# A change to a kernel

A Trainium2 kernel in Tile for eight cores. Each change is traced through the code before it is run; then its result is given, and at the end why.

## The inputs

From the reference program:

~~~python
D_MODEL = 2048
BATCH = 1
SEQ = 512
DEPTH = 1
HG_HEADS = 8
HG_HEAD_DIM = 128
HG_WIDTH = HG_HEADS * HG_HEAD_DIM
ML_HEADS = 4
ML_QK_DIM = 128
ML_V_DIM = 256
ML_QK_WIDTH = ML_HEADS * ML_QK_DIM
ML_V_WIDTH = ML_HEADS * ML_V_DIM
ML_CONV = 4
CHUNK = 64
D_FF = 5632
FFN_CONV = 3
EPS = 1e-6
SPLIT_SIZES = (HG_WIDTH, HG_WIDTH, HG_WIDTH, HG_WIDTH, 2 * ML_QK_WIDTH, ML_V_WIDTH, ML_V_WIDTH, ML_HEADS, ML_HEADS, D_MODEL, D_MODEL)
IN_WIDTH = sum(SPLIT_SIZES)
FG_OFFSET = sum(SPLIT_SIZES[:8])
kernel_name = "hybrid_hgrn2_mlstm_convffn_block"
_drawn_inputs = setup_float32
def setup_float32(seed: int = 0) -> dict:
    key = jax.random.key(0)
    ks = jax.random.split(key, 24)
    f32 = jnp.float32
    def nrm(k, shape, scale):
        return jax.random.normal(k, shape, f32) * scale
    def gains(k, shape):
        return 1.0 + nrm(k, shape, 0.05)
    b_in = nrm(ks[6], (DEPTH, IN_WIDTH), 0.02)
    b_in = b_in.at[:, FG_OFFSET:FG_OFFSET + ML_HEADS].add(jnp.linspace(3.0, 6.0, ML_HEADS, dtype=f32))
    return {
        "x": nrm(ks[0], (BATCH, SEQ, D_MODEL), 1.0),
        "norm_mix_pre": gains(ks[1], (DEPTH, D_MODEL)),
        "norm_mix_post": gains(ks[2], (DEPTH, D_MODEL)),
        "norm_ffn_pre": gains(ks[3], (DEPTH, D_MODEL)),
        "norm_ffn_post": gains(ks[4], (DEPTH, D_MODEL)),
        "w_in": nrm(ks[5], (DEPTH, D_MODEL, IN_WIDTH), D_MODEL ** -0.5),
        "b_in": b_in,
        "hg_lb_logits": nrm(ks[7], (DEPTH + 1, HG_WIDTH), 0.1),
        "hg_norm": gains(ks[8], (DEPTH, HG_WIDTH)),
        "ml_conv_w": nrm(ks[9], (DEPTH, ML_CONV, 2 * ML_QK_WIDTH), ML_CONV ** -0.5),
        "ml_conv_b": nrm(ks[10], (DEPTH, 2 * ML_QK_WIDTH), 0.02),
        "ml_norm": gains(ks[11], (DEPTH, ML_V_WIDTH)),
        "w_up_a": nrm(ks[12], (DEPTH, HG_WIDTH, D_MODEL), HG_WIDTH ** -0.5),
        "w_up_b": nrm(ks[13], (DEPTH, ML_V_WIDTH, D_MODEL), ML_V_WIDTH ** -0.5),
        "w_out": nrm(ks[14], (DEPTH, D_MODEL, D_MODEL), D_MODEL ** -0.5),
        "ffn_w_gate": nrm(ks[15], (DEPTH, D_MODEL, D_FF), D_MODEL ** -0.5),
        "ffn_w_up": nrm(ks[16], (DEPTH, D_MODEL, D_FF), D_MODEL ** -0.5),
        "ffn_conv_w": nrm(ks[17], (DEPTH, FFN_CONV, D_FF), FFN_CONV ** -0.5),
        "ffn_conv_b": nrm(ks[18], (DEPTH, D_FF), 0.02),
        "ffn_w_down": nrm(ks[19], (DEPTH, D_FF, D_MODEL), D_FF ** -0.5),
    }
def setup_float32(seed=0):
    import zlib
    import numpy as np
    out = dict(_drawn_inputs(seed))
    spreads = {}
    factors = {'hg_lb_logits': 6.629, 'ml_conv_b': 6.63, 'ffn_conv_b': 4.901}
    for name, (base, spread) in spreads.items():
        noise = np.random.default_rng([zlib.crc32(name.encode()), seed]).standard_normal(out[name].shape)
        drawn = base * np.exp(spread * noise) if base else spread * noise
        out[name] = __import__('jax').numpy.asarray(drawn.astype(out[name].dtype))
    for name, factor in factors.items():
        out[name] = (out[name] * factor).astype(out[name].dtype)
    return out
def setup_inputs():
    return {k: jnp.asarray(v).astype(jnp.bfloat16) for k, v in setup_float32(0).items()}
~~~

## The kernel

This version passes the check below. Parts that the changes do not touch are left out, as marked.

~~~python
import numpy as np
from concourse import bass, mybir
BF = mybir.dt.bfloat16
F32 = mybir.dt.float32
ALU = mybir.AluOpType
ACT = mybir.ActivationFunctionType
AX = mybir.AxisListType
ALL = ("core_a", "core_b", "hbm")
EPS = 1e-6
D = 2048
T = 512
H = 256
K1 = 1024
def input_shard_spec():
    return {
        "norm_mix_post": (None, ALL),
        "norm_ffn_pre": (None, ALL),
        "norm_ffn_post": (None, ALL),
        "hg_lb_logits": (None, ALL),
        "hg_norm": (None, ALL),
        "ml_norm": (None, ALL),
        "w_up_a": (None, None, ALL),
# ... lines 23 to 30 left out
def _tables():
    i = np.arange(128)
    le = (i[:, None] <= i[None, :])
    maskbig = np.where(le, 0.0, 1e4)
    hgmask = (le & (i[:, None] // 64 == i[None, :] // 64)).astype(np.float64)
    sel = np.zeros((8, 16))
    for r in range(8):
        sel[r, 0:8] = (np.arange(8) // 2 == r // 2)
        sel[r, 8:12] = (np.arange(4) == r // 2)
        sel[r, 12:16] = (np.arange(4) == r // 2)
    big = np.concatenate([le.astype(np.float64), maskbig, hgmask], axis=1)
    return np.eye(128, dtype=np.float32), big.astype(np.float32), sel.astype(np.float32)
def kernel(tc, ins, outs):
    nc = tc.nc
    V, S, PE, G, SP = nc.vector, nc.scalar, nc.tensor, nc.gpsimd, nc.sync
# ... lines 46 to 49 left out
    sel_d = nc.inline_tensor(sel_np, name="tab_sel")
    x_d = ins["x"][0]
    win = ins["w_in"][0].rearrange("(k p) n -> p k n", p=128)
    bin_ = ins["b_in"][0]
    GROUPS = [list(range(8))]
    with (
        tc.sbuf_pool(name="P", bufs=1) as P,
        tc.sbuf_pool(name="C", bufs=1) as C,
        tc.psum_pool(name="ps", bufs=4) as PS,
        tc.manual_schedule(),
    ):
        def at(off_k, shape, dt, name):
            return P.tile(shape, dt, name=name, offset=int(off_k * K1))
        def region(lo, hi):
            pos = [lo * K1]
            def alloc(shape, dt, name):
                n = int(np.prod(shape[1:])) * (4 if dt == F32 else 2)
                t = P.tile(shape, dt, name=name, offset=int(pos[0]))
                pos[0] += -(-n // 32) * 32
                assert pos[0] <= hi * K1, name
                return t
            return alloc
        xt = [at(4 * j, [128, D], BF, f"x{j}") for j in range(4)]
        Wiv = at(16, [128, 16, 264], BF, "Wiv")
        Wqk = at(24.5, [128, 16, 128], BF, "Wqk")
        Wf = at(28.5, [128, 16, 128], BF, "Wf")
        Wq = at(32.5, [128, 16, 128], BF, "Wq")
        Wga = at(40, [128, 16, 256], BF, "Wga")
        Wog = at(48, [128, 16, 256], BF, "Wog")
        Wgb = at(56, [128, 16, 256], BF, "Wgb")
        hT = at(64, [128, 2, 16, H], BF, "hT")
        qkrec = at(80, [128, 8, T], BF, "qkrec")
        Wfu = at(88.5, [128, 16, 640], BF, "Wfu")
        yrec = at(111, [128, 8, 2, T], BF, "yrec")
        Wua = at(127, [128, 8, 256], BF, "Wua")
        Wub = at(131, [128, 8, 256], BF, "Wub")
        mrec = at(135, [128, 8, 2, T], BF, "mrec")
        u_a = at(160, [128, 8, 2, H], BF, "u_a")
        junk = at(152, [128, D], BF, "junk")
        xo = at(108.5, [128, 4, 256], BF, "xo")
        sgf = at(152, [128, T], F32, "sgf")
        kk = at(154, [128, T], F32, "kk")
        expb = at(168, [128, T], F32, "expb")
        Mbc = at(170, [128, T], F32, "Mbc")
        Dt = at(172, [128, 4, 128], F32, "Dt")
        hn = at(174, [128, 4, 128], F32, "hn")
        bcum = at(170, [128, T], F32, "bcum")
        expn = at(158, [128, T], F32, "expn")
        RX = region(0, 16)
        RU = region(176, 190.6)
        RV = region(36.5, 40)
        ident_f = C.tile([128, 128], F32, name="ident_f")
        big = C.tile([128, 384], F32, name="big")
        tri, maskbig = big[:, 0:128], big[:, 128:256]
        ident = C.tile([128, 128], BF, name="ident")
        ones_bf = C.tile([128, 128], BF, name="ones_bf")
        hgmask = C.tile([128, 128], mybir.dt.uint16, name="hgmask")
        ones_f = C.tile([128, 128], F32, name="ones_f")
        mhalf = C.tile([128, 8], F32, name="mhalf")
        epsc = C.tile([128, 1], F32, name="epsc")
        sel = C.tile([128, 16], F32, name="sel")
        prow1 = C.tile([38, 128], BF, name="prow1")
        prowf = at(172, [4, 704], BF, "prowf")
        pf = C.tile([128, 80], F32, name="pf")
        bivb = C.tile([128, 520], BF, name="bivb")
        g3b = C.tile([128, 256], BF, name="g3b")
        ld = lambda dst, src: SP.dma_start(out=dst, in_=src)
        XS = 1280
        for j in range(2):
            ld(xt[j][:, 0:XS], x_d[j * 128:(j + 1) * 128, 0:XS])
            ld(xt[j][:, XS:], x_d[j * 128:(j + 1) * 128, XS:])
        b1 = ins["b_in"][0:1, :]
        pid = SP.partition_id()
        head = pid // 2
        qkoff = (pid // 2) * 128 + (pid % 2) * 512
        paced = []
        hold = []
        uop = []
        def big_ld(dst, src, depth=2):
            i = SP.dma_start(out=dst, in_=src)
            for o in paced[-depth:][:1] * (len(paced) >= depth) + hold:
                tc.add_manual_dep(i.ins, o.ins.name,
                                  mybir.DependencyInfo(mybir.DependencyClass.Sync, mybir.DependencyReason.DATA))
            hold.clear()
            paced.append(i)
        wcol = lambda dst, off, n: ld(dst, win[:, :, bass.ds(off, n)])
        kview = lambda n, lo, hi: ins[n][0].rearrange("(k p) n -> p k n", p=128)[:, :, lo:hi]
        S.dma_start(out=ident_f[:], in_=id_d[:, :])
        S.dma_start(out=prow1[0:16, :], in_=ins["norm_mix_pre"][0].rearrange("(k p) -> k p", p=128))
        for c in range(0, 16, 4):
            ld(Wga[:, c:c + 4, :], win[:, c:c + 4, bass.ds(pid * 256 + 7176, 256)])
        ld(xt[2][:], x_d[256:384, :])
        ld(xt[3][:], x_d[384:512, :])
        bg = bin_[7176:11272].rearrange("(m r p) -> m r p", m=2, p=128)
        for m in range(2):
            ld(prow1[22 + 2 * m:24 + 2 * m, :], bg[m, bass.ds(pid * 2, 2), :])
        ld(prow1[20:21, :], b1[:, bass.ds(qkoff + 4096, 128)])
        ld(prow1[21:22, :], ins["ml_conv_b"][0:1, bass.ds(qkoff, 128)])
        ld(prow1[26:30, :], ins["ml_conv_w"][0][:, bass.ds(qkoff, 128)])
        b4 = bin_[0:4096].rearrange("(m h p) -> m h p", m=4, p=128)
        ld(prow1[16:20, :], b4[:, bass.ds(pid, 1), :].rearrange("m o p -> m (o p)"))
        wcol(Wqk[:], qkoff + 4096, 128)
        ld(prow1[30:32, :], ins["hg_lb_logits"][:, :])
        ld(prow1[32:33, :], ins["hg_norm"][:, :])
        ld(prow1[33:34, :], ins["ml_norm"][:, :])
        ld(prow1[34:36, :], ins["norm_mix_post"][0].rearrange("(b p) -> b p", p=128))
        ld(prow1[36:38, :], ins["norm_ffn_pre"][0].rearrange("(b p) -> b p", p=128))
        wcol(Wf[:], pid * 128 + 1024, 128)
        ld(prowf[0:3, :], ins["ffn_conv_w"][0])
        ld(prowf[3:4, :], ins["ffn_conv_b"][0:1, :])
        ld(bivb[:, 0:128], b1[:, bass.ds(pid * 128 + 2048, 128)].broadcast_to([128, 128]))
        wcol(Wiv[:, :, 0:128], pid * 128 + 2048, 128)
        ld(bivb[:, 128:256], b1[:, bass.ds(pid * 128 + 5120, 128)].broadcast_to([128, 128]))
        ld(bivb[:, 256:264], b1[:, 7168:7176].broadcast_to([128, 8]))
        ld(Wiv[:, :, 256:264], win[:, :, 7168:7176])
        wcol(Wiv[:, :, 128:256], pid * 128 + 5120, 128)
        wcol(Wq[:], pid * 128, 128)
        ld(sel[:], sel_d[bass.ds(pid, 1), :].broadcast_to([128, 16]))
        ld(big[:], big_d[:, :])
        wcol(Wog[:, :, 0:128], pid * 128 + 6144, 128)
        ld(bivb[:, 264:392], b1[:, bass.ds(pid * 128 + 6144, 128)].broadcast_to([128, 128]))
        ld(bivb[:, 392:520], b1[:, bass.ds(pid * 128 + 3072, 128)].broadcast_to([128, 128]))
        wcol(Wog[:, :, 128:256], pid * 128 + 3072, 128)
        ld(xo[:], x_d.rearrange("(j p) d -> p j d", p=128)[:, :, bass.ds(pid * 256, 256)])
        ld(g3b[:], ins["norm_ffn_post"][0:1, :].broadcast_to([128, 256]))
        V.memset(ones_bf[:], 1.0)
        V.memset(ones_f[:], 1.0)
        V.memset(mhalf[:], -0.5)
        V.memset(epsc[:], EPS)
        V.tensor_copy(ident[:], ident_f[:])
        def rsq(dst, src, n, scale):
            V.tensor_scalar(dst, src, scale, EPS, ALU.mult, ALU.add)
            G.tensor_tensor(out=dst, in0=dst, in1=mhalf[:, 0:n], op=ALU.pow)
        nsem = [0]
        def send(cc, dst, src):
            sem = cc.sems[nsem[0]]
            nsem[0] += 1
            inc = cc.remote_dma_broadcast_einops(dst, src, remote_sem=sem, repeat="R p f -> S p R f")
            cc.wait_inc(sem, inc, acquire=[dst])
        hsl = [slice(0, H), slice(H, T)]
        ssr = [C.tile([128, 8, 2], F32, name=f"ssr{i}") for i in range(2)]
        strec = [C.tile([128, 8, 6], F32, name=f"strec{i}") for i in range(2)]
        hqb = C.tile([128, 1], F32, name="hqb")
        ssx = C.tile([128, 4], F32, name="ssx")
        sga = C.tile([128, 2, T], BF, name="sga")
        sgb = C.tile([128, 2, T], BF, name="sgb")
        xoT = C.tile([128, 2, T], BF, name="xoT")
        uu = [u_a, None]
        W1 = region(0, 16)
        def mm16(p, W, c0, n0, n1, k0=0, k1=16):
            for k in range(k0, k1):
                if n1 - n0 == T:
                    PE.matmul(p[:].rearrange("p (h t) -> p h t", h=2), W[:, k, c0:c0 + 128], hT[:, :, k, :],
                              start=(k == 0), stop=(k == 15))
                else:
                    PE.matmul(p[:], W[:, k, c0:c0 + 128], hT[:, n0 // H, k, :], start=(k == 0), stop=(k == 15))
        def h_tok(j, k):
            return hT[:, j // 2, k, (j % 2) * 128:(j % 2) * 128 + 128]
        def proj(W, c0, n0, n1, tag="mm"):
            p = PS.tile([128, n1 - n0], F32, name="pp", tag=tag)
            mm16(p, W, c0, n0, n1)
            return p
        def gate_half(W, dst, col, hh, blocks):
            for b in blocks:
                p = proj(W, b * 128, hh * H, (hh + 1) * H)
                S.activation(dst[:, b, hsl[hh]], p[:], ACT.Sigmoid, bias=pf[:, col + b:col + b + 1])
        qab = {}
        def up_part(hh, b):
            sl = hsl[hh]
            qa = PS.tile([128, H], F32, name="qa", tag="mm")
            for r in range(8):
                PE.matmul(qa[:], Wua[:, r, b * 128:(b + 1) * 128], yrec[:, r, 0, sl], start=(r == 0), stop=(r == 7))
            qb = PS.tile([128, H], F32, name="qb", tag="mm")
            for r in range(8):
                PE.matmul(qb[:], Wub[:, r, b * 128:(b + 1) * 128], yrec[:, r, 1, sl], start=(r == 0), stop=(r == 7))
            qab[hh, b] = qa, qb
        def up_merge(cc, hh, b):
            sl = hsl[hh]
            qa, qb = qab[hh, b]
            i = 2 * hh + b
            V.tensor_tensor(m1[b][:], qa[:], sga[:, b, sl], ALU.mult)
            V.tensor_tensor(m2[b][:], qb[:], sgb[:, b, sl], ALU.mult)
            V.tensor_tensor(mg[i][:], m1[b][:], m2[b][:], ALU.add)
            send(cc, mrec[:, :, b, sl], mg[i][:])
        def wout_half(cc, hh, blocks=(0, 1)):
            sl = hsl[hh]
            for b in blocks:
                p = PS.tile([128, H], F32, name="pmo", tag="mm")
                for i in range(16):
                    bb, r = i // 8, i % 8
                    PE.matmul(p[:], Wout[:, 2 * r + bb, b * 128:(b + 1) * 128], mrec[:, r, bb, sl],
                              start=(i == 0), stop=(i == 15))
                g1c = pf[:, 34 + b:35 + b]
                V.tensor_scalar(mo1[:, b, sl], p[:], g1c, None, ALU.mult)
                S.activation(sqs[b][:, 0, :], p[:], ACT.Square)
                V.tensor_tensor(sqs[b][:, 1, :], mo1[:, b, sl], xoT[:, b, sl], ALU.mult)
                V.tensor_tensor(sqs[b][:, 2, :], mo1[:, b, sl], mo1[:, b, sl], ALU.mult)
        def wout_stats(cc, hh):
            pst = PS.tile([128, 6], F32, name="pst", tag="ra", bufs=2)
            for jj in range(2):
                for s in (0, 2, 1):
                    for b in range(2):
                        PE.matmul(pst[:, jj * 3 + s:jj * 3 + s + 1], sqs[b][:, s, jj * 128:(jj + 1) * 128],
                                  ones_bf[:, 0:1], start=(b == 0), stop=(b == 1))
            V.tensor_copy(stt[hh][:], pst[:])
            send(cc, strec[hh][:], stt[hh][:])
        def stats(hh):
            h2 = slice(2 * hh, 2 * hh + 2)
            V.tensor_reduce(st6[:], strec[hh][:].rearrange("p r s -> p s r"), AX.X, ALU.add)
            s3 = st6[:].rearrange("p (j s) -> p j s", s=3)
            rsq(r1[:, h2], s3[:, :, 0], 2, 1.0 / D)
            diags(r1, dg1, hh)
            bcast(dg1, r1b, hh)
            V.tensor_tensor(t2[:], s3[:, :, 2], r1[:, h2], ALU.mult)
            V.scalar_tensor_tensor(t2[:], s3[:, :, 1], 2.0, t2[:], ALU.mult, ALU.add)
            V.tensor_tensor(t2[:], t2[:], r1[:, h2], ALU.mult)
            V.tensor_tensor(t2[:], t2[:], ssx[:, h2], ALU.add)
            rsq(r2[:, h2], t2[:], 2, 1.0 / D)
        def diags(rc, dg, hh):
            for jj in range(2):
                c = rc[:, 2 * hh + jj:2 * hh + jj + 1]
                V.tensor_scalar(dg[jj][:], ident_f[:], c, None, ALU.mult)
                if len(dg) == 4:
                    V.scalar_tensor_tensor(dg[2 + jj][:], ident_f[:], c, dg[jj][:], ALU.mult, ALU.subtract)
        def bcast(dg, rb, hh):
            pb = PS.tile([128, 2, 128], F32, name="pb", tag="ra", bufs=2)
            n = len(dg)
            for jj in range(2):
                for i in range(jj, n, 2):
                    PE.matmul(pb[:, jj, :], ones_bf[:], dg[i][:], start=(i == jj), stop=(i >= n - 2))
            S.copy(rb[:, hsl[hh]], pb[:].rearrange("p j t -> p (j t)"))
        def make_u(cc, hh):
            sl = hsl[hh]
            for b in range(2):
                V.tensor_tensor(x2T[:, b, sl], mo1[:, b, sl], r1b[:, sl], ALU.mult)
                V.tensor_tensor(x2T[:, b, sl], x2T[:, b, sl], xoT[:, b, sl], ALU.add)
                uop.append(V.tensor_scalar(us[hh][:, b, :], x2T[:, b, sl], pf[:, 36 + b:37 + b], None, ALU.mult))
                send(cc, uu[hh][:, :, b, :], us[hh][:, b, :])
        with tc.collective(
            replica_groups=GROUPS,
            shared_outs=[qkrec[:], yrec[:], mrec[:], ssr[0][:], ssr[1][:], u_a[:], strec[0][:]],
            sems=15,
        ) as cc:
            warm = PS.tile([128, 128], F32, name="warm", tag="ro", bufs=2)
            def keep_warm(n):
                for _ in range(n):
                    PE.matmul(warm[:], ones_bf[:], ones_bf[:], start=True, stop=True)
            ssp = C.tile([128, 8], F32, name="ssp")
            sspd = C.tile([128, 2], F32, name="sspd")
            rx = C.tile([128, 4], F32, name="rx")
            diag = [C.tile([128, 128], BF, name=f"diag{j}") for j in range(4)]
            dg1 = diag[0:2]
            cj = lambda t, j: t[:, j:j + 1]
            def xss(j, n=1152):
                S.activation(junk[:, 0:n], xt[j][:, 0:n], ACT.Square, accum_out=cj(ssp, 2 * j))
                V.scalar_tensor_tensor(junk[:, n:], xt[j][:, n:], 1.0, xt[j][:, n:], ALU.mult, ALU.mult,
                                       accum_out=cj(ssp, 2 * j + 1))
            def xrs(j):
                V.tensor_scalar(sspd[:], ssp[:, 2 * j:2 * j + 2], 1.0 / D, EPS, ALU.mult, ALU.add, accum_out=cj(rx, j))
                G.tensor_tensor(out=cj(rx, j), in0=cj(rx, j), in1=mhalf[:, 0:1], op=ALU.pow)
            def xdiag(j):
                V.tensor_scalar(diag[j][:], ident[:], cj(rx, j), None, ALU.mult)
            rbx = at(151, [128, T], BF, "rbx")
            def xev(dst, src, k, eng):
                if eng == "a":
                    S.activation(dst, src, ACT.Copy, scale=pf[:, k:k + 1])
                else:
                    V.tensor_scalar(dst, src, pf[:, k:k + 1], None, ALU.mult)
            def xtr0(k):
                pt = PS.tile([128, H], BF, name="pt", tag=("ra", "ro")[k % 2], bufs=2)
                for j in range(2):
                    PE.transpose(pt[:, j * 128:(j + 1) * 128], xt[j][:, k * 128:(k + 1) * 128], ident[:])
                xev(hT[:, 0, k, :], pt[:], k, "va"[k % 2])
            def xtr1(j, i):
                pt = PS.tile([128, 2, 128], BF, name="pt", tag=("ra", "ro")[i % 2], bufs=2)
                for c in range(2):
                    k = 2 * i + c
                    PE.transpose(pt[:, c, :], xt[j][:, k * 128:(k + 1) * 128], ident[:])
                for c in range(2):
                    xev(h_tok(j, 2 * i + c), pt[:, c, :], 2 * i + c, "vavvavva"[i])
            def xrb(hh):
                pb = PS.tile([128, H], F32, name="pb", tag="ra", bufs=2)
                for jj in range(2):
                    PE.matmul(pb[:, jj * 128:(jj + 1) * 128], ones_bf[:], diag[2 * hh + jj][:], start=True, stop=True)
                V.tensor_copy(rbx[:, hsl[hh]], pb[:])
            def hscale(hh, c):
                v = hT[:, hh, 4 * c:4 * c + 4, :]
                V.tensor_tensor(v, v, rbx[:, hsl[hh]].rearrange("p (o t) -> p o t", o=1).broadcast_to([128, 4, H]), ALU.mult)
            def ga_evac(p, b, hh):
                V.tensor_tensor(p[:], p[:], rbx[:, hsl[hh]], ALU.mult)
                S.activation(sga[:, b, hsl[hh]], p[:], ACT.Sigmoid, bias=pf[:, 22 + b:23 + b])
            keep_warm(30)
            xss(0, XS)
            pfp = PS.tile([128, 72], BF, name="pfp", tag="ro", bufs=2)
            PE.transpose(pfp[:, 0:16], prow1[0:16, :], ident[0:16, 0:16])
            V.tensor_copy(pf[:, 0:16], pfp[:, 0:16])
            keep_warm(6)
            pga = [PS.tile([128, H], F32, name="pga", tag="mm") for _ in range(2)]
            LAG = 8
            for k in range(16 + LAG):
                if k < 16:
                    xtr0(k)
                if k >= LAG:
                    q = k - LAG
                    for b in range(2):
                        mm16(pga[b], Wga, b * 128, 0, H, q, q + 1)
                if k == 12:
                    xrs(0)
                    xss(1, XS)
                    xrs(1)
                if k == 15:
                    xdiag(0)
                    xdiag(1)
                if k == LAG + 10:
                    xrb(0)
                    hscale(0, 0)
                    hscale(0, 1)
            for i in range(8):
                xtr1(2, i)
            hscale(0, 2)
            hscale(0, 3)
            xss(2)
            xrs(2)
            pfp2 = PS.tile([128, 72], BF, name="pfp2", tag="ro", bufs=2)
            PE.transpose(pfp2[:, 0:38], prow1[:], ident[0:38, 0:38])
            V.tensor_copy(pf[:, 16:38], pfp2[:, 16:38])
            xdiag(2)
            pgb0 = PS.tile([128, H], F32, name="pga", tag="mm")
            for i in range(10):
                if i < 8:
                    xtr1(3, i)
                if i >= 2:
                    mm16(pgb0, Wga, 0, H, T, 2 * i - 4, 2 * i - 2)
            xss(3)
            xrs(3)
            xdiag(3)
            for b in range(2):
                ga_evac(pga[b], b, 0)
            pqk = PS.tile([128, T], F32, name="pqk", tag="mm")
            for k in range(16):
                PE.matmul(pqk[:, 0:H], Wqk[:, k, :], hT[:, 0, k, :], start=(k == 0), stop=(k == 15))
                if k == 8:
                    xrb(1)
            for c in range(4):
                hscale(1, c)
            ga_evac(pgb0, 0, 1)
            sspv = ssp[:].rearrange("p (j s) -> p j s", s=2)
            V.tensor_tensor(ssx[:], sspv[:, :, 0], sspv[:, :, 1], ALU.add)
            V.tensor_tensor(pf[:, 38:40], pf[:, 34:36], pf[:, 36:38], ALU.mult)
            V.tensor_scalar(hqb[:], pf[:, 16:17], 0.5, None, ALU.mult)
            uq = RX([128, 3 + T], BF, "uq")
            acq = RX([128, T], F32, "acq")
            sgc = RX([128, T], BF, "sgc")
            qk1 = RX([128, T], BF, "qk1")
            qkT = RX([128, 2, T], BF, "qkT")
            G.memset(uq[:, 0:3], 0.0)
            reset = RU([128, T], BF, "reset")
# ... lines 407 to 419 left out
            S.activation(uq[:, 3:], p[:], ACT.Identity, bias=pf[:, 20:21])
            V.tensor_scalar(acq[:], uq[:, 3:], pf[:, 29:30], pf[:, 21:22], ALU.mult, ALU.add)
            for j in range(3):
                V.scalar_tensor_tensor(acq[:], uq[:, j:j + T], pf[:, 26 + j:27 + j], acq[:], ALU.mult, ALU.add)
            S.activation(sgc[:], acq[:], ACT.Sigmoid)
            V.tensor_tensor(qk1[:], acq[:], sgc[:], ALU.mult)
            send(cc, qkrec[:], qk1[:])
            SP.dma_start(out=qkT[:], in_=qkrec[:, bass.ds(head * 2, 2), :])
            big_ld(Wgb[:], win[:, :, bass.ds(pid * 256 + 9224, 256)])
            big_ld(Wua[:], kview("w_up_a", 0, 256))
            big_ld(Wub[:], kview("w_up_b", 0, 256))
            qT, kT = qkT[:, 0, :], qkT[:, 1, :]
            lbc = C.tile([128, 3], F32, name="lbc")
            dl = C.tile([128, 1], F32, name="dl")
# ... lines 434 to 437 left out
            g8 = C.tile([128, 4, 8], F32, name="g8")
            gt = C.tile([128, 4, 2], F32, name="gt")
# ... lines 440 to 445 left out
            def iv_mm(j, k0=0, k1=16):
                if k0 == 0:
                    piv[j] = PS.tile([128, 264], F32, name="piv", tag="mm")
                p = piv[j]
                for k in range(k0, k1):
                    PE.matmul(p[:], h_tok(j, k), Wiv[:, k, :], start=(k == 0), stop=(k == 15))
            def iv_evac(j):
                V.tensor_tensor(iv[:, j, 0:256], piv[j][:, 0:256], bivb[:, 0:256], ALU.add)
            def g8_evac(j):
                V.tensor_tensor(g8[:, j, :], piv[j][:, 256:264], bivb[:, 256:264], ALU.add)
            p = proj(Wf, 0, 0, T)
            S.activation(sgf[:], p[:], ACT.Sigmoid, bias=pf[:, 17:18])
            V.tensor_scalar(kk[:], sgf[:], lbc[:, 2:3], lbc[:, 1:2], ALU.mult, ALU.add)
            S.activation(sgf[:], sgf[:], ACT.Ln, scale=lbc[:, 1:2], bias=lbc[:, 0:1])
            V.tensor_tensor_scan(bcum[:], reset[:], sgf[:], 0.0, ALU.mult, ALU.add)
            S.activation(expn[:], bcum[:], ACT.Exp, scale=-1.0)
            S.activation(expb[:], bcum[:], ACT.Exp)
            iv_mm(0)
            pff = PS.tile([128, 24], BF, name="pff", tag="ro", bufs=2)
            for i in range(6):
                w = 128 if i < 5 else 64
                PE.transpose(pff[0:w, 4 * i:4 * i + 4], prowf[:, i * 128:i * 128 + w], ident[0:4, 0:4])
            g8_evac(0)
            iv_evac(0)
# ... lines 470 to 473 left out
            V.tensor_tensor(ke[:], ki[:].rearrange("p (n c) -> p n c", c=64),
                            ebv[:, :, 63:64].broadcast_to([128, 8, 64]), ALU.mult)
            V.tensor_copy(hgmask[:], big[:, 256:384])
            g8_evac(1)
            iv_evac(1)
            g1 = C.tile([128, 4], F32, name="g1")
            lnw = C.tile([128, 1], F32, name="lnw")
            ebase = C.tile([128, 4], F32, name="ebase")
# ... lines 482 to 490 left out
            pk = PS.tile([128, 4, 128], BF, name="pk", tag="ro", bufs=2)
            for i in range(4):
                PE.transpose(pk[:, i, :], kef[:, i * 128:(i + 1) * 128], ident[:])
            S.copy(kz[0:64, :, 0, :], pk[0:64])
            S.copy(kz[64:128, :, 1, :], pk[64:128])
            iv_mm(3, 7, 16)
            g8_evac(3)
            lf = C.tile([128, 4], F32, name="lf")
            lfc = C.tile([128, 5], F32, name="lfc")
            V.memset(lfc[:, 0:1], 0.0)
            Bc = C.tile([128, 4], F32, name="Bc")
            ac = C.tile([128, 4], F32, name="ac")
            em = C.tile([128, 4], F32, name="em")
            lnc = C.tile([128, 1], F32, name="lnc")
            V.memset(lnc[:], 0.5 * float(np.log(128.0)))
            V.tensor_tensor(g8[:], g8[:], sel[:, 8:16].rearrange("p (o h) -> p o h", o=1).broadcast_to([128, 4, 8]),
                            ALU.mult)
            V.tensor_reduce(gt[:], g8[:].rearrange("p j (g h) -> p j g h", h=4), AX.X, ALU.add)
            igv, fgv = gt[:, :, 0], gt[:, :, 1]
            V.scalar_tensor_tensor(g1[:], fgv, -1.0, fgv, ALU.mult, ALU.min)
            G.tensor_tensor(out=g1[:], in0=ebase[:], in1=g1[:], op=ALU.pow)
            S.activation(g1[:], g1[:], ACT.Ln, bias=ones_f[:, 0:1])
            iv_evac(3)
            pq = PS.tile([128, T], F32, name="pq", tag="mm")
            mm16(pq, Wq, 0, 0, T, 0, 4)
            pkv = [PS.tile([128, 4, 128], F32, name=f"pkv{i}", tag=("ro", "ra")[i], bufs=2) for i in range(2)]
            def kv_mm(n):
                PE.matmul(pkv[n // 4][:, n % 4, :], kz[:, n // 2, n % 2, :], iv[:, n // 2, 0:128], start=True, stop=True)
            Sb = RU([128, 7, 128], BF, "Sb")
            Sf = RU([128, 2, 128], F32, "Sf")
            def state(n):
                p = pkv[n // 4][:, n % 4, :]
                if n == 0:
                    V.tensor_copy(Sf[:, 1, :], p)
                else:
                    V.scalar_tensor_tensor(Sf[:, (n + 1) % 2, :], Sf[:, n % 2, :], ebv[:, n, 63:64], p,
                                           ALU.mult, ALU.add)
                G.tensor_copy(Sb[:, n, :], Sf[:, (n + 1) % 2, :])
            pog = []
            og_at = [0, 0]
            def og(n):
                for _ in range(n):
                    j, k = og_at
                    if j == 4:
                        return
                    if k == 0:
                        pog.append(PS.tile([128, 256], F32, name="pog", tag="mm"))
                    PE.matmul(pog[j][:], h_tok(j, k), Wog[:, k, :], start=(k == 0), stop=(k == 15))
                    og_at[1] += 1
                    if og_at[1] == 16:
                        og_at[0], og_at[1] = j + 1, 0
            ogs = RU([128, 4, 256], BF, "ogs")
            th = P.tile([128, 4, 256], BF, name="th", offset=1056)
            def og_evac(j):
                V.tensor_tensor(ogs[:, j, :], pog[j][:], bivb[:, 264:520], ALU.add)
                S.activation(th[:, j, :], ogs[:, j, :], ACT.Tanh, scale=0.5)
            for n in range(7):
                kv_mm(n)
            mm16(pq, Wq, 0, 0, T, 4, 8)
            state(0)
            state(1)
            V.scalar_tensor_tensor(lf[:], fgv, 0.0, g1[:], ALU.min, ALU.subtract)
            V.tensor_tensor_scan(lfc[:, 1:5], ones_f[:, 0:4], lf[:], 0.0, ALU.mult, ALU.add)
            pB = PS.tile([128, 4], F32, name="pB", tag="ro", bufs=2)
            PE.matmul(pB[:], tri, lf[:], start=True, stop=False)
            PE.matmul(pB[:], ones_f[:], lfc[:, 0:4], start=False, stop=True)
            for n in range(2, 4):
                state(n)
            V.tensor_tensor(ac[:], igv, pB[:], ALU.subtract)
            V.tensor_copy(Bc[:], pB[:])
            for n in range(4, 7):
                state(n)
            mm16(pq, Wq, 0, 0, T, 8, 12)
            pa = PS.tile([128, T], F32, name="pa", tag="ra", bufs=2)
            for j in range(4):
                PE.matmul(pa[:, j * 128:(j + 1) * 128], ac[:, j:j + 1].broadcast_to([128, 128]), ident_f[:],
                          start=True, stop=True)
            V.tensor_tensor_scan(Mbc[:], ones_f[:, 0:1].broadcast_to([128, T]), pa[:], 0.0, ALU.mult, ALU.max)
            mm16(pq, Wq, 0, 0, T, 12, 16)
            Wfg = at(16, [128, 16, 640], BF, "Wfg")
            def wf_ld(W, n, e):
                for c in range(0, 16, 4):
                    big_ld(W[:, c:c + 4, e], kview(n, 0, 640)[:, c:c + 4, e])
            wfg2 = lambda: wf_ld(Wfg, "ffn_w_gate", slice(256, 640))
            wf_ld(Wfu, "ffn_w_up", slice(0, 256))
            wf_ld(Wfg, "ffn_w_gate", slice(0, 256))
            wf_ld(Wfu, "ffn_w_up", slice(256, 640))
            S.activation(thq[:], pq[:], ACT.Tanh, scale=0.5, bias=hqb[:])
            psT = PS.tile([128, 4, 128], F32, name="psT", tag="ro", bufs=2)
            for j in range(4):
                sl = slice(j * 128, (j + 1) * 128)
                PE.matmul(psT[:, j, :], kT[:, sl], qT[:, sl], start=True, stop=True)
            pk2 = PS.tile([128, 3, 128], BF, name="pk2", tag="ro", bufs=2)
            for j in range(3):
                PE.transpose(pk2[:, j, :], kT[:, j * 128:(j + 1) * 128], ident[:])
            ss4 = C.tile([128, 4], F32, name="ss4")
            jk = RX([128, 128], BF, "jk")
            po = {}
            def hg_out(hh):
                po[hh] = p = PS.tile([128, 2, 128], F32, name="po", tag="ra", bufs=2)
                for jj in range(2):
                    j = 2 * hh + jj
                    PE.matmul(p[:, jj, :], at_sb[:, j, :], iv[:, j, 0:128], start=True, stop=False)
                    if j:
                        PE.matmul(p[:, jj, :], qz[:, j, 0, :], Sb[:, 2 * j - 1, :], start=False, stop=False)
                    PE.matmul(p[:, jj, :], qz[:, j, 1, :], Sb[:, 2 * j, :], start=False, stop=True)
                for jj in range(2):
                    S.activation(jk[:], p[:, jj, :], ACT.Square, accum_out=ss4[:, 2 * hh + jj:2 * hh + jj + 1])
            Db = RU([128, 4, 128], BF, "Db")
            gb = RV([128, 3, 128], BF, "gb")
# ... lines 601 to 605 left out
            e5 = C.tile([128, 5], F32, name="e5")
            Mend = Mbc[:].rearrange("p (j t) -> p j t", t=128)[:, :, 127]
            def dts(hh):
                for j in (2 * hh, 2 * hh + 1):
                    Mj = Mbc[:, j * 128:(j + 1) * 128]
                    V.scalar_tensor_tensor(Dt[:, j, :], Mj, ac[:, j:j + 1], maskbig, ALU.subtract, ALU.max)
                S.activation(Db[:, 2 * hh:2 * hh + 2, :], Dt[:, 2 * hh:2 * hh + 2, :], ACT.Exp, scale=-1.0)
            def pms(hh):
                h2 = slice(2 * hh, 2 * hh + 2)
                V.tensor_tensor(Pm[:, h2, :], psT[:, h2, :], Db[:, h2, :], ALU.mult)
            def gbe(j):
                S.activation(gb[:, j, :], Mbc[:, 128 * j + 128:128 * j + 256], ACT.Exp, scale=-1.0,
                             bias=Mbc[:, 128 * j + 127:128 * j + 128])
# ... lines 619 to 625 left out
            qe = RX([128, T], BF, "qe")
            V.scalar_tensor_tensor(qe[:], pq[:], pf[:, 16:17], expb[:], ALU.add, ALU.mult)
            pms(0)
            V.tensor_tensor(qp[:, 0, :], qT[:, 128:256], gb[:, 0, :], ALU.mult)
# ... lines 630 to 633 left out
            pc = PS.tile([128, 3, 129], F32, name="pc", tag="mm")
# ... lines 635 to 638 left out
            pM = PS.tile([128, 4], F32, name="pM", tag="ro", bufs=2)
# ... lines 640 to 644 left out
            pat = PS.tile([128, 4, 128], F32, name="pat", tag="ra", bufs=2)
# ... lines 646 to 655 left out
            SQ = 0.5 * 128.0 ** -0.5
            ssl = C.tile([128, 4], F32, name="ssl")
            den = C.tile([128, 4], F32, name="den")
            rden = C.tile([128, 4], F32, name="rden")
            sst = C.tile([128, 8, 2], F32, name="sst")
            ssum = C.tile([128, 2], F32, name="ssum")
            rdb = C.tile([128, 4], F32, name="rdb")
            rda = C.tile([128, 4], F32, name="rda")
            ybt = P.tile([128, 4, 128], BF, name="ybt", offset=3104)
            yg = RX([128, 4, 128], BF, "yg")
            ya = P.tile([128, T], BF, name="ya", offset=4128)
            yb = RX([128, T], BF, "yb")
            dga = [P.tile([128, 128], BF, name=f"dga{j}", offset=int(K1 * (168 + j / 4))) for j in range(4)]
            dgb = [P.tile([128, 128], BF, name=f"dgb{j}", offset=int(K1 * (169 + j / 4))) for j in range(4)]
            pns = {}
            def ml_mm(hh):
                pns[hh] = pn = PS.tile([128, 2, 129], F32, name="pn", tag="mm")
                for j in (2 * hh, 2 * hh + 1):
                    jj = j - 2 * hh
                    PE.matmul(pn[:, jj, :], Pm[:, j, :], iv[:, j, 128:257], start=True, stop=(j == 0))
                    if j:
                        PE.matmul(pn[:, jj, :], qp[:, j - 1, :], Cb[:, j - 1, :], start=False, stop=True)
            def ml_out(hh):
                pn = pns[hh]
                h2 = slice(2 * hh, 2 * hh + 2)
                V.scalar_tensor_tensor(den[:, h2], pn[:, :, 128], -1.0, em[:, h2], ALU.mult, ALU.max)
                V.tensor_tensor(den[:, h2], den[:, h2], pn[:, :, 128], ALU.max)
                V.reciprocal(rden[:, h2], den[:, h2])
                for j in (2 * hh, 2 * hh + 1):
                    V.tensor_scalar(hn[:, j, :], pn[:, j - 2 * hh, 0:128], rden[:, j:j + 1], None, ALU.mult)
                    S.activation(jk[:], hn[:, j, :], ACT.Square, accum_out=ssl[:, j:j + 1])
                send(cc, ssr[hh][:], ssl[:, h2])
            def hg_norm(hh):
                h2 = slice(2 * hh, 2 * hh + 2)
                rsq(rda[:, h2], ss4[:, h2], 2, SQ * SQ / 128)
                V.scalar_tensor_tensor(ogs[:, h2, 128:256], th[:, h2, 128:256], 1.0, ogs[:, h2, 128:256], ALU.add, ALU.mult)
                V.tensor_tensor(yg[:, h2, :], po[hh][:], ogs[:, h2, 128:256], ALU.mult)
                for j in (2 * hh, 2 * hh + 1):
                    V.tensor_scalar(dga[j][:], ident[:], rda[:, j:j + 1], None, ALU.mult)
            def ml_norm(hh):
                h2 = slice(2 * hh, 2 * hh + 2)
                V.scalar_tensor_tensor(ybt[:, h2, :], th[:, h2, 0:128], 1.0, hn[:, h2, :], ALU.add, ALU.mult)
                V.tensor_tensor(sst[:], ssr[hh][:], sel[:, 0:8].rearrange("p (r o) -> p r o", o=1).broadcast_to([128, 8, 2]),
                                ALU.mult)
                V.tensor_reduce(ssum[:], sst[:].rearrange("p r s -> p s r"), AX.X, ALU.add)
                rsq(rdb[:, h2], ssum[:], 2, 1.0 / 256)
            def ml_diag(hh):
                for j in (2 * hh, 2 * hh + 1):
                    V.tensor_scalar(dgb[j][:], ident[:], rdb[:, j:j + 1], None, ALU.mult)
            def y_send(hh, which):
                src, dg, dst, gain, sc = ((yg, dga, ya, 32, 0.5 * SQ), (ybt, dgb, yb, 33, 0.5))[which]
                py = PS.tile([128, H], F32, name="py", tag="ro", bufs=2)
                for jj in range(2):
                    PE.matmul(py[:, jj * 128:(jj + 1) * 128], src[:, 2 * hh + jj, :], dg[2 * hh + jj][:], start=True, stop=True)
                V.tensor_scalar(dst[:, hsl[hh]], py[:], pf[:, gain:gain + 1], sc, ALU.mult, ALU.mult)
                send(cc, yrec[:, :, which, hsl[hh]], dst[:, hsl[hh]])
# ... lines 712 to 727 left out
            pgb = [PS.tile([128, H], F32, name="pgb", tag="mm") for _ in range(2)]
# ... lines 729 to 748 left out
            stt = [C.tile([128, 6], F32, name=f"stt{i}") for i in range(2)]
            r1 = C.tile([128, 4], F32, name="r1")
            r2 = C.tile([128, 4], F32, name="r2")
            t2 = C.tile([128, 2], F32, name="t2")
            st6 = C.tile([128, 6], F32, name="st6")
# ... lines 754 to 765 left out
            pg1 = PS.tile([128, H], F32, name="pp", tag="mm")
            mm16(pg1, Wga, 128, H, T, 0, 8)
            for b in range(2):
                px = PS.tile([128, T], BF, name="px", tag="ra", bufs=2)
# ... lines 770 to 777 left out
            pgb = [PS.tile([128, H], F32, name="pgb", tag="mm") for _ in range(2)]
# ... lines 779 to 818 left out
        gp = [C.tile([128, 2 + H], BF, name=f"gp{i}") for i in range(2)]
        halo = C.tile([128, 6, 2], BF, name="halo")
        def ffn_mm(W, c0, hh, p=None, i0=0, i1=16):
            p = p or PS.tile([128, H], F32, name="pf", tag="mm")
            for i in range(i0, i1):
                b, r = i // 8, i % 8
                PE.matmul(p[:], W[:, 2 * r + b, c0:c0 + 128], uu[hh][:, r, b, :], start=(i == 0), stop=(i == 15))
            return p
        def ffn_evac(cc, i, hh, pg, pu):
# ... lines 828 to 832 left out
            P_ = slice(0, 128 if i < 5 else 64)
            O_ = P_ if i < 5 else slice(64, 128)
# ... lines 835 to 846 left out
        def ffn_block(cc, i, hh):
            if i < 5:
                pg = ffn_mm(Wfg, i * 128, hh)
                pu = ffn_mm(Wfu, i * 128, hh)
            else:
                pg = pu = ffn_mm(Wtl, 0, hh)
            ffn_evac(cc, i, hh, pg, pu)
        def tails(hh):
            for m in range(4):
                S.copy(arec[0:64, 2 * m, 5, hsl[hh]], arec[64:128, 2 * m + 1, 5, hsl[hh]])
        nsem[0] = 0
        with tc.collective(replica_groups=GROUPS, shared_outs=[uu[1][:], strec[1][:], arec[:], x2r[:]], sems=16) as cc:
# ... lines 859 to 883 left out
            for b in range(2):
                px = PS.tile([128, 4, 128], BF, name="px2", tag="ra", bufs=2)
# ... lines 886 to 895 left out
        fst = C.tile([128, 8, 2], F32, name="fst")
        nsem[0] = 0
        with tc.collective(replica_groups=GROUPS, shared_outs=[t[:] for t in frec] + [fst[:]], sems=6) as cc:
# ... lines 899 to 903 left out
            s3 = C.tile([128, 16], F32, name="s3")
            r3 = C.tile([128, 4], F32, name="r3")
            def down(j):
                sl = slice(j * 128, (j + 1) * 128)
                w = 256 if j < 3 else 128
                for h in range(256 // w):
                    e = slice(h * w, h * w + w)
                    p = PS.tile([128, w], F32, name="pd", tag="mm")
# ... lines 912 to 924 left out
            def final_r(j):
                st = frec[j][:, :, 128:129] if j < 3 else fst[:]
                ns = 1 if j < 3 else 2
                r = r3[:, j:j + 1]
                V.tensor_scalar(s3[:, 0:8 * ns].rearrange("p (r o) -> p r o", o=ns), st, 1.0 / D, EPS,
                                ALU.mult, ALU.add, accum_out=r)
                G.tensor_tensor(out=r, in0=r, in1=mhalf[:, 0:1], op=ALU.pow)
# ... lines 932 to 964 left out
~~~

## The check

Each version is built for the chip and then run in the instruction-level simulator with its race detector on. The run must end, and the outputs must be finite and agree with the reference within bounds. A version can fail by a data race, a semaphore race, a deadlock, NaN or inf, wrong values, a read of memory that it has not written, or a refusal by the build. The simulator fills memory that was never written with NaN and refuses most reads of bytes that still belong to an earlier tile. Tile gives a tile its slot at its first write; tiles of one tag take their slots in the order in which the code first writes them, while other ready work may be reordered; a deadlock over slots is found when the kernel is built.

## Change 1, to the kernel above

~~~diff
--- before.py
+++ after.py
@@ -86,6 +86,7 @@
         mrec = at(135, [128, 8, 2, T], BF, "mrec")
         u_a = at(160, [128, 8, 2, H], BF, "u_a")
         junk = at(152, [128, D], BF, "junk")
+        xow = at(156, [64, D], BF, "xow")
         xo = at(108.5, [128, 4, 256], BF, "xo")
         sgf = at(152, [128, T], F32, "sgf")
         kk = at(154, [128, T], F32, "kk")
@@ -138,6 +139,8 @@
         S.dma_start(out=prow1[0:16, :], in_=ins["norm_mix_pre"][0].rearrange("(k p) -> k p", p=128))
         for c in range(0, 16, 4):
             ld(Wga[:, c:c + 4, :], win[:, c:c + 4, bass.ds(pid * 256 + 7176, 256)])
+            if c == 0:
+                ld(xow[:], x_d[bass.ds(pid * 64, 64), :])
         ld(xt[2][:], x_d[256:384, :])
         ld(xt[3][:], x_d[384:512, :])
         bg = bin_[7176:11272].rearrange("(m r p) -> m r p", m=2, p=128)
@@ -189,6 +192,7 @@
         hsl = [slice(0, H), slice(H, T)]
         ssr = [C.tile([128, 8, 2], F32, name=f"ssr{i}") for i in range(2)]
         strec = [C.tile([128, 8, 6], F32, name=f"strec{i}") for i in range(2)]
+        rxr = C.tile([64, 8, 2], F32, name="rxr")
         hqb = C.tile([128, 1], F32, name="hqb")
         ssx = C.tile([128, 4], F32, name="ssx")
         sga = C.tile([128, 2, T], BF, name="sga")
@@ -287,28 +291,26 @@
                 send(cc, uu[hh][:, :, b, :], us[hh][:, b, :])
         with tc.collective(
             replica_groups=GROUPS,
-            shared_outs=[qkrec[:], yrec[:], mrec[:], ssr[0][:], ssr[1][:], u_a[:], strec[0][:]],
-            sems=15,
+            shared_outs=[qkrec[:], yrec[:], mrec[:], ssr[0][:], ssr[1][:], u_a[:], strec[0][:], rxr[:]],
+            sems=16,
         ) as cc:
             warm = PS.tile([128, 128], F32, name="warm", tag="ro", bufs=2)
             def keep_warm(n):
                 for _ in range(n):
                     PE.matmul(warm[:], ones_bf[:], ones_bf[:], start=True, stop=True)
-            ssp = C.tile([128, 8], F32, name="ssp")
-            sspd = C.tile([128, 2], F32, name="sspd")
-            rx = C.tile([128, 4], F32, name="rx")
-            diag = [C.tile([128, 128], BF, name=f"diag{j}") for j in range(4)]
-            dg1 = diag[0:2]
-            cj = lambda t, j: t[:, j:j + 1]
-            def xss(j, n=1152):
-                S.activation(junk[:, 0:n], xt[j][:, 0:n], ACT.Square, accum_out=cj(ssp, 2 * j))
-                V.scalar_tensor_tensor(junk[:, n:], xt[j][:, n:], 1.0, xt[j][:, n:], ALU.mult, ALU.mult,
-                                       accum_out=cj(ssp, 2 * j + 1))
-            def xrs(j):
-                V.tensor_scalar(sspd[:], ssp[:, 2 * j:2 * j + 2], 1.0 / D, EPS, ALU.mult, ALU.add, accum_out=cj(rx, j))
-                G.tensor_tensor(out=cj(rx, j), in0=cj(rx, j), in1=mhalf[:, 0:1], op=ALU.pow)
-            def xdiag(j):
-                V.tensor_scalar(diag[j][:], ident[:], cj(rx, j), None, ALU.mult)
+            ssp = C.tile([64, 2], F32, name="ssp")
+            sspd = C.tile([64, 2], F32, name="sspd")
+            rx2 = C.tile([64, 2], F32, name="rx2")
+            dgx = at(150, [64, 8, 64], BF, "dgx")
+            dg1 = [C.tile([128, 128], BF, name=f"dg1{j}") for j in range(2)]
+            def xnorm():
+                S.activation(junk[0:64, 0:1152], xow[:, 0:1152], ACT.Square, accum_out=ssp[:, 0:1])
+                V.scalar_tensor_tensor(junk[0:64, 1152:], xow[:, 1152:], 1.0, xow[:, 1152:], ALU.mult, ALU.mult,
+                                       accum_out=ssp[:, 1:2])
+                V.tensor_scalar(sspd[:], ssp[:], 1.0 / D, EPS, ALU.mult, ALU.add, accum_out=rx2[:, 0:1])
+                V.tensor_tensor(rx2[:, 1:2], ssp[:, 0:1], ssp[:, 1:2], ALU.add)
+                G.tensor_tensor(out=rx2[:, 0:1], in0=rx2[:, 0:1], in1=mhalf[0:64, 0:1], op=ALU.pow)
+                send(cc, rxr[:], rx2[:])
             rbx = at(151, [128, T], BF, "rbx")
             def xev(dst, src, k, eng):
                 if eng == "a":
@@ -326,12 +328,13 @@
                     k = 2 * i + c
                     PE.transpose(pt[:, c, :], xt[j][:, k * 128:(k + 1) * 128], ident[:])
                 for c in range(2):
-                    xev(h_tok(j, 2 * i + c), pt[:, c, :], 2 * i + c, "vavvavva"[i])
-            def xrb(hh):
-                pb = PS.tile([128, H], F32, name="pb", tag="ra", bufs=2)
-                for jj in range(2):
-                    PE.matmul(pb[:, jj * 128:(jj + 1) * 128], ones_bf[:], diag[2 * hh + jj][:], start=True, stop=True)
-                V.tensor_copy(rbx[:, hsl[hh]], pb[:])
+                    xev(h_tok(j, 2 * i + c), pt[:, c, :], 2 * i + c, "avaavaav"[i])
+            def xrb():
+                V.tensor_tensor(dgx[:], ident[0:64, 0:64].rearrange("p (o t) -> p o t", o=1).broadcast_to([64, 8, 64]),
+                                rxr[:, :, 0:1].broadcast_to([64, 8, 64]), ALU.mult)
+                pb = PS.tile([128, T], F32, name="pb", tag="ra", bufs=2)
+                PE.matmul(pb[:], ones_bf[0:64, :], dgx[:].rearrange("p r t -> p (r t)"), start=True, stop=True)
+                S.copy(rbx[:], pb[:])
             def hscale(hh, c):
                 v = hT[:, hh, 4 * c:4 * c + 4, :]
                 V.tensor_tensor(v, v, rbx[:, hsl[hh]].rearrange("p (o t) -> p o t", o=1).broadcast_to([128, 4, H]), ALU.mult)
@@ -339,7 +342,6 @@
                 V.tensor_tensor(p[:], p[:], rbx[:, hsl[hh]], ALU.mult)
                 S.activation(sga[:, b, hsl[hh]], p[:], ACT.Sigmoid, bias=pf[:, 22 + b:23 + b])
             keep_warm(30)
-            xss(0, XS)
             pfp = PS.tile([128, 72], BF, name="pfp", tag="ro", bufs=2)
             PE.transpose(pfp[:, 0:16], prow1[0:16, :], ident[0:16, 0:16])
             V.tensor_copy(pf[:, 0:16], pfp[:, 0:16])
@@ -349,52 +351,38 @@
             for k in range(16 + LAG):
                 if k < 16:
                     xtr0(k)
+                if k == 10:
+                    xnorm()
                 if k >= LAG:
                     q = k - LAG
                     for b in range(2):
                         mm16(pga[b], Wga, b * 128, 0, H, q, q + 1)
-                if k == 12:
-                    xrs(0)
-                    xss(1, XS)
-                    xrs(1)
-                if k == 15:
-                    xdiag(0)
-                    xdiag(1)
-                if k == LAG + 10:
-                    xrb(0)
-                    hscale(0, 0)
-                    hscale(0, 1)
             for i in range(8):
                 xtr1(2, i)
-            hscale(0, 2)
-            hscale(0, 3)
-            xss(2)
-            xrs(2)
             pfp2 = PS.tile([128, 72], BF, name="pfp2", tag="ro", bufs=2)
             PE.transpose(pfp2[:, 0:38], prow1[:], ident[0:38, 0:38])
             V.tensor_copy(pf[:, 16:38], pfp2[:, 16:38])
-            xdiag(2)
             pgb0 = PS.tile([128, H], F32, name="pga", tag="mm")
-            for i in range(10):
+            for i in range(12):
                 if i < 8:
                     xtr1(3, i)
-                if i >= 2:
-                    mm16(pgb0, Wga, 0, H, T, 2 * i - 4, 2 * i - 2)
-            xss(3)
-            xrs(3)
-            xdiag(3)
-            for b in range(2):
-                ga_evac(pga[b], b, 0)
+                if i >= 4:
+                    mm16(pgb0, Wga, 0, H, T, 2 * i - 8, 2 * i - 6)
+                if i == 7:
+                    xrb()
+            for c in range(4):
+                hscale(0, c)
             pqk = PS.tile([128, T], F32, name="pqk", tag="mm")
             for k in range(16):
                 PE.matmul(pqk[:, 0:H], Wqk[:, k, :], hT[:, 0, k, :], start=(k == 0), stop=(k == 15))
-                if k == 8:
-                    xrb(1)
             for c in range(4):
                 hscale(1, c)
+            for b in range(2):
+                ga_evac(pga[b], b, 0)
             ga_evac(pgb0, 0, 1)
-            sspv = ssp[:].rearrange("p (j s) -> p j s", s=2)
-            V.tensor_tensor(ssx[:], sspv[:, :, 0], sspv[:, :, 1], ALU.add)
+            for j in range(4):
+                for p in range(2):
+                    G.tensor_copy(ssx[64 * p:64 * p + 64, j:j + 1], rxr[:, 2 * j + p, 1:2])
             V.tensor_tensor(pf[:, 38:40], pf[:, 34:36], pf[:, 36:38], ALU.mult)
             V.tensor_scalar(hqb[:], pf[:, 16:17], 0.5, None, ALU.mult)
             uq = RX([128, 3 + T], BF, "uq")
~~~

### Trace

1. The diff, in order.
- `xow = at(156, [64, D], BF)` is a new SBUF tile of 64 partitions and 4096 bytes per partition, at 156K to 160K.
- `ld(xow[:], x_d[bass.ds(pid * 64, 64), :])` is a new SP load after the first Wga piece.
- `rxr` is a new C tile [64, 8, 2] F32. It joins `shared_outs`, and `sems` goes from 15 to 16.
- `ssp`, `sspd`, `rx`, `diag`, `cj`, `xss`, `xrs` and `xdiag` are replaced by `ssp`, `sspd`, `rx2`, `dgx = at(150, [64, 8, 64], BF)`, a separate `dg1` and `xnorm`.
- The `xtr1` engine string changes. `xrb` now fills all of `rbx` from one PSUM tile of tag "ra".
- The main loop, the `pgb0` loop, and the order of `hscale` and `ga_evac` change. `ssx` is now filled by eight GpSimd copies.

2. `xow`: which tiles share 156K to 160K? `junk` occupies 152K to 156K, `kk` 154K to 156K, `expn` 158K to 160K, and `u_a` starts at 160K. Of these, only `expn` overlaps. It is first written by `S.activation(expn[:], bcum[:], ACT.Exp, scale=-1.0)`, long after `xnorm` has read `xow`. `expn` also depends on the Wf projection of scaled `hT`, which needs `xnorm`, so no cycle arises. The load writes all 64 partitions, with rows pid*64 to pid*64+63 and a last row of 511.

3. Semaphores. Printed sends of the first collective are one for qk, two for `ssr`, four for `yrec`, four for `mrec`, one for `strec[0]` and two for `u_a`. That is 14 against a constant of 15, so the old value either had one spare or covers a left-out send. The change adds one send and one semaphore, so `cc.sems[nsem[0]]` stays in range. The second collective already uses `sems=16`.

4. `xnorm` at k == 10. Square sums go over columns 0:1152 on ScalarE and 1152:2048 on VectorE, into `ssp[:, 0:1]` and `ssp[:, 1:2]`. `rx2[:, 0:1]` gets the mean plus `EPS` through `accum_out` and then the power -0.5 on GpSimd, as `xrs` formed it. `rx2[:, 1:2]` gets the raw sum. Both columns are written before `send(cc, rxr[:], rx2[:])`. The destination [64, 8, 2] and source [64, 2] match "R p f -> S p R f", as `ssr` does with 128 partitions. `junk[0:64, ...]` is only a sink.

5. Does the exchange hang on engine order? For its data the send needs only `xow`, `ident`-free arithmetic and `mhalf`. The first reader of `rxr` is `xrb` at i == 7 of the `pgb0` loop, later on every queue. No core waits for a peer's `rxr` data before issuing its own send, so this exchange by itself closes no cycle.

6. Values through `xrb`. `dgx[q, r, t] = ident[q, t] * rxr[q, r, 0]`. The K=64 matmul with `ones_bf[0:64, :]` gives pb column r*64+t equal to the factor of token t on rank r. Rank 0 yields tokens 0 to 63, rank 3 tokens 192 to 255, and rank 7 tokens 448 to 511. That matches `x_d[pid * 64 ...]`. The tile is 512 fp32, which is one bank.

7. PSUM slots. `pga` twice, `pgb0` and `pqk` take the four "mm" slots. `ga_evac` for both `pga` tiles now follows `pqk`, yet none of these needs a fifth slot first in the printed order. Tag "ra" sees `xtr1` at i = 0, 2, 4 and 6 and then `pb`. Tag "ro" sees `pfp2` between the two `xtr1` loops. Each is evacuated by its own following instruction.

8. `hT` scaling. The `pgb0` trips run i = 4 to 11 and k = 0..1 to 14..15, over unscaled `hT`, and all `xtr1(3, i)` end at i = 7. `hscale(0, c)` follows every `pga` and `pgb0` matmul, then `pqk` reads scaled data, and `hscale(1, c)` follows. `ga_evac` multiplies the unscaled sums by `rbx`. Each column is scaled exactly once.

9. `ssx` copies. For j = 0 the sources are `rxr[:, 0, 1:2]` and `rxr[:, 1, 1:2]`. For j = 3 they are ranks 6 and 7. Output partitions are 0:64 and 64:128, so token j*128 + 64p + q is right and all four columns are written before `stats`. With p = 1, GpSimd reads partitions 0 to 63 and writes 64 to 127. The Trainium skill's GPSIMD reference says core k serves partitions 16k to 16k+15, and does not say whether input and output may start apart. No PSUM is touched. This stays a small open risk.

10. `dg1` is now its own pair of [128, 128] tiles, and `diags(r1, dg1, hh)` writes both before `bcast` reads them. Left-out lines could still name `diag` or `cj`, and this is not guessed at.

11. `dgx`: who else owns 150K to 151K? It spans 8*64*2 = 1024 bytes, from 150K to 151K. `mrec = at(135, [128, 8, 2, T], BF)` spans 8*2*512*2 = 16384 bytes, from 135K to 151K. So `dgx` lies wholly on the last kilobyte of `mrec`, its rank 7, b = 1 rows. `rbx` at 151K starts exactly where `mrec` ends.

12. Does that overlap close by time? `mrec` is in `shared_outs` of the collective inside which `dgx` is first written. Its data arrives in `up_merge`, after `yrec` from all cores, which depends on `rbx` and so on `dgx`. As data flow alone, remote writes would come after the `dgx` matmul.

13. Ownership is different. Peers write a shared output on the strength of the collective's ready signals, so these bytes must be held for the peers from the collective's opening. The printed layout agrees: `qkrec` 80K-88K, `yrec` 111K-127K, `mrec` 135K-151K and `u_a` 160K-168K overlap no other printed tile used in this collective before the change, and `uu = [u_a, None]` leaves the second u buffer to a later collective. `dgx` is the first printed exception.

14. Following it: with `mrec` held from entry, the write of `dgx` needs `mrec` released, which comes after its last reader, `wout_half`. `wout_half` needs `up_merge`, which needs `yrec`, then the projections over scaled `hT`, then `rbx`, then the `dgx` matmul. The `dgx` write thus waits on itself. If instead the slot were taken only at `cc.wait_inc(sem, inc, acquire=[dst])`, the order of step 12 would hold and the overlap would be harmless. The printed lines do not show `collective`'s body, which leaves some doubt.

15. Weighing. The arithmetic, slots, semaphores and new reads close. The deciding access is the VectorE write of `dgx` into bytes of a shared output of the open collective. The likely first failure is a slot cycle found at build, ahead of a race report on those bytes. A refusal of the partition-shifting GpSimd copy ranks well below. The forecast is a deadlock, with a pass possible only under the late-acquire reading.

Verdict before the run: it deadlocks (chance of passing: 24 in 100).

### Result

The version deadlocked.

~~~text
concourse.bass_interp.DeadlockException: Deadlock detected!
Tile dgx_216 (needed by I-456, InstTensorTensor from kernel.py::333) is waiting for a slot of tag 'offset=153600 bytes=1024 bufs=1 align_bytes=32' of pool 'P' (bufs=1); live tiles on the bytes of that tag's free slots: mrec_122.
If tiles on the same bytes must be live at the same time, give one of them other bytes, for example with offset= or a larger ring window.
Core 0, ins I-458, InstMatmult from kernel.py::336 deadlocked waiting for instruction I-456, InstTensorTensor from kernel.py::333 to complete in instruction I-458
Core 0, ins I-459, InstTensorCopy from kernel.py::337 deadlocked waiting for instruction I-458, InstMatmult from kernel.py::336 to complete in instruction I-459
Core 0, ins I-460, InstMatmult from kernel.py::209 deadlocked waiting for instruction I-458, InstMatmult from kernel.py::336 to start in instruction I-460
Core 0, ins I-461, InstMatmult from kernel.py::209 deadlocked waiting for instruction I-460, InstMatmult from kernel.py::209 to start in instruction I-461
Core 0, ins I-462, InstMatmult from kernel.py::209 deadlocked waiting for instruction I-461, InstMatmult from kernel.py::209 to start in instruction I-462
Core 0, ins I-467, InstMatmult from kernel.py::209 deadlocked waiting for instruction I-466, InstMatmult from concourse/kern
~~~

## Trying a fix

Step 14 found this. The refused slot, `offset=153600 bytes=1024`, is `dgx` at 150K, and the live tile `mrec_122` is the shared output held for the peers. `dgx` needs bytes outside it; 168K to 169K is printed only for the later `expb` and `dga` tiles.

~~~diff
--- before.py
+++ after.py
@@ -302,5 +302,5 @@
             sspd = C.tile([64, 2], F32, name="sspd")
             rx2 = C.tile([64, 2], F32, name="rx2")
-            dgx = at(150, [64, 8, 64], BF, "dgx")
+            dgx = at(168, [64, 8, 64], BF, "dgx")
             dg1 = [C.tile([128, 128], BF, name=f"dg1{j}") for j in range(2)]
             def xnorm():
~~~

`dgx` then starts where `u_a` ends and, of the printed tiles, shares bytes only with `expb` and `dga0` to `dga3`. `expb` is written from the Wf projection of scaled `hT`, which already follows the `dgx` matmul, so no printed cycle remains. Left-out tiles at 168K, the partition-shifting copies into `ssx`, or a fault in the cut part of the message could still fail the run. These weigh less than the closed slot cycle. Chance of passing: 83 in 100.

The patched version passed the check.

The run confirms that `dgx` fits at 168K to 169K and that no other fault stopped the check; the patched version was not run on a chip. The patch cures the fault for the check. It gives up neither the exchange nor any printed overlap, since `expb` already depended on the `dgx` matmul. The forecast's worry about left-out tiles at 168K did not come true. 174K, under `hn`, is another place where only a later printed tile lies; left-out tiles may lie there.

## Why change 1 failed

The rule is that a shared output is live before this core's first use of it. It comes from the message together with the `shared_outs` list, where `mrec[:]` stands. Before the change the factors went through the `diag` tiles of pool `C`, away from these bytes, and no printed tile used in this collective overlapped a shared output.

On a chip. The build stops while the instructions are being ordered, so no program exists and nothing reaches a chip.

The trace in hindsight. The forecast was right. Steps 11, 13 and 14 decided it, and they hold: the kilobyte at 150K, the ownership of a shared output from the collective's opening, and the cycle through `wout_half`. Step 12's ordering of the data is real, but step 13 rightly set it aside, since a slot is held and not only used.

Step 13 inferred early ownership from the layout and from ready signals, and the message confirms that `mrec` is live when `dgx` asks. That closes step 14's late-acquire doubt. The chain in steps 12 and 14 rests partly on left-out calls of `up_merge` and `wout_half`.

The patched version keeps the GpSimd copies of step 9, so the check accepts them. Its pass also settles step 10's doubt about left-out uses of `diag` or `cj`.

To carry over. When a scratch tile at a fixed offset is first written inside a collective, compare its byte range with every buffer in `shared_outs`, and count each of those as live from the opening until its last use, even if its data arrives much later.
